# A change to a kernel

A Trainium2 kernel in raw Bass. Each change is traced through the code before it is run; then its result is given, and at the end why.

## The inputs

From the reference program:

~~~python
D_MODEL = 2048
BATCH = 1
SEQ = 256
DEPTH = 2
DEC_BATCH = 8
DEC_SEQ = 8
PAST_LEN = 2048
PAGE_SIZE = 128
N_A_LAYERS = DEPTH // 2
N_B_LAYERS = DEPTH - N_A_LAYERS
HEAD_SIZE_A = 64
N_HEADS_A = D_MODEL // HEAD_SIZE_A
D_DECAY_LORA = max(32, int(round(1.8 * math.sqrt(D_MODEL) / 32)) * 32)
D_AAA_LORA = max(32, int(round(1.8 * math.sqrt(D_MODEL) / 32)) * 32)
HEAD_DIM_B = 128
N_HEADS_B = D_MODEL // HEAD_DIM_B
Q_BLOCK = 128
RMS_EPS = 1e-6
LNX_EPS = 64e-5
kernel_name = "rwkv7_yoco_stickbreaking_step"
_drawn_inputs = setup_inputs
def setup_inputs(seed: int = 0) -> dict:
    key = jax.random.key(seed)
    ks = jax.random.split(key, 32)
    f32 = jnp.float32
    D = D_MODEL
    nrm = lambda i, shape: jax.random.normal(ks[i], shape, f32)
    n_pages = PAST_LEN // PAGE_SIZE
    n_used = DEC_BATCH * n_pages
    n_pool = n_used + max(1, n_used // 4)
    page_table = jax.random.permutation(ks[6], n_pool)[:n_used].reshape(DEC_BATCH, n_pages).astype(jnp.int32)
    return {
        "x_prompt": nrm(0, (BATCH, SEQ, D)),
        "x_sample": nrm(1, (DEC_BATCH, DEC_SEQ, D)),
        "state_shift": nrm(2, (N_A_LAYERS, DEC_BATCH, D)),
        "state_wkv": 0.1 * nrm(3, (N_A_LAYERS, DEC_BATCH, N_HEADS_A, HEAD_SIZE_A, HEAD_SIZE_A)),
        "cache_k": nrm(4, (n_pool, PAGE_SIZE, N_HEADS_B, HEAD_DIM_B)),
        "cache_v": nrm(5, (n_pool, PAGE_SIZE, N_HEADS_B, HEAD_DIM_B)),
        "page_table": page_table,
        "a_norm": 1.0 + 0.02 * nrm(7, (N_A_LAYERS, D)),
        "a_mu": jax.random.uniform(ks[8], (N_A_LAYERS, 6, D), f32),
        "a_w_rkvg": nrm(9, (N_A_LAYERS, 4, D, D)) * D ** -0.5,
        "a_w0": jax.random.uniform(ks[10], (N_A_LAYERS, D), f32, minval=-3.0, maxval=1.0),
        "a_w1": nrm(11, (N_A_LAYERS, D, D_DECAY_LORA)) * D ** -0.5,
        "a_w2": nrm(12, (N_A_LAYERS, D_DECAY_LORA, D)) * 0.1 * D_DECAY_LORA ** -0.5,
        "a_a0": 0.1 * nrm(13, (N_A_LAYERS, D)),
        "a_a1": nrm(14, (N_A_LAYERS, D, D_AAA_LORA)) * D ** -0.5,
        "a_a2": nrm(15, (N_A_LAYERS, D_AAA_LORA, D)) * 0.1 * D_AAA_LORA ** -0.5,
        "a_k_k": 0.85 + 0.05 * nrm(16, (N_A_LAYERS, D)),
        "a_k_a": 1.0 + 0.05 * nrm(17, (N_A_LAYERS, D)),
        "a_r_k": 0.1 * nrm(18, (N_A_LAYERS, N_HEADS_A, HEAD_SIZE_A)),
        "a_lnx_g": 1.0 + 0.02 * nrm(19, (N_A_LAYERS, D)),
        "a_lnx_b": 0.02 * nrm(20, (N_A_LAYERS, D)),
        "a_w_o": nrm(21, (N_A_LAYERS, D, D)) * D ** -0.5,
        "kv_norm": 1.0 + 0.02 * nrm(22, (D,)),
        "w_kv": nrm(23, (D, 2 * D)) * D ** -0.5,
        "b_norm": 1.0 + 0.02 * nrm(24, (N_B_LAYERS, D)),
        "b_w_qg": nrm(25, (N_B_LAYERS, D, 2 * D)) * D ** -0.5,
        "b_logit_bias": jax.random.uniform(ks[28], (N_B_LAYERS, N_HEADS_B), f32, minval=-10.0, maxval=-4.0),
        "b_w_o": nrm(26, (N_B_LAYERS, D, D)) * D ** -0.5,
        "final_norm": 1.0 + 0.02 * nrm(27, (D,)),
    }
def setup_inputs(seed=0):
    import zlib
    import numpy as np
    out = dict(_drawn_inputs(seed))
    spreads = {}
    factors = {'a_w1': 5.793,
     'a_w2': 5.987,
     'a_k_k': 3.556,
     'a_lnx_g': 6.903,
     'a_lnx_b': 6.741,
     'kv_norm': 2.827,
     'b_norm': 8.0,
     'final_norm': 2.828}
    for name, (base, spread) in spreads.items():
        noise = np.random.default_rng([zlib.crc32(name.encode()), seed]).standard_normal(out[name].shape)
        drawn = base * np.exp(spread * noise) if base else spread * noise
        out[name] = __import__('jax').numpy.asarray(drawn.astype(out[name].dtype))
    for name, factor in factors.items():
        out[name] = (out[name] * factor).astype(out[name].dtype)
    return out
~~~

## The kernel

This version passes the check below. Parts that the changes do not touch are left out, as marked.

~~~python
import math
from contextlib import ExitStack
import concourse.bass as bass
from concourse import mybir
F32 = mybir.dt.float32
F32R = mybir.dt.float32r
I32 = mybir.dt.int32
ALU = mybir.AluOpType
ACT = mybir.ActivationFunctionType
P = 128
D = 2048
NM = D // P
SEQ, NB, TS = 256, 8, 8
TOK = SEQ + NB * TS
LORA = 96
NHB, DH = 16, 128
PAGE, NPAGE = 128, 16
L = 64
NCH = SEQ // L
RMS_EPS, LNX_EPS = 1e-6, 64e-5
DECAY = math.exp(-0.5)
SCALE = 1.0 / math.sqrt(DH)
# ... lines 23 to 29 stand in the diff
SPILL = [n for n in PROJ if n not in RESIDUAL] + ["s", "a"]
SP_I = {n: i for i, n in enumerate(SPILL)}
QC = 4
GW = 512
LEAD = 4
class Core:
    pass
def weight_buffers(nc, ctx, c_):
    def sb(name, shape):
        return ctx.enter_context(nc.sbuf_tensor(c_.name(name), shape, F32))
    c_.wraw = sb("wraw", [P, 4, QC, GW])
    c_.stage = sb("stage", [P, 4, TOK])
    c_.sig = sb("sig", [P, 4, TOK])
    c_.xtmp = sb("xtmp", [P, 2, 4, TOK])
    c_.xsq = c_.xtmp[:, 0]
    c_.rs = sb("rs", [P, TOK])
def x_buffers(nc, ctx, c_):
    c_.xhi = ctx.enter_context(nc.sbuf_tensor(c_.name("xhi"), [P, NM, TOK], F32R))
    c_.xlo = ctx.enter_context(nc.sbuf_tensor(c_.name("xlo"), [P, NM, TOK], F32R))
# ... lines 49 to 51 left out
def load_group(c_, sp, n, grp, prior):
    for q in range(4):
        if prior is not None:
            sp.wait_ge(c_.wlo_ready, 4 * prior + q + 1)
        sp.dma_start(c_.wraw[:, q], weight_chunk(c_, n, grp, q)).then_inc(c_.w_in[q], 16)
def store_group(c_, sp, n, grp, g_all, spilled):
    sp.wait_ge(c_.evacuated, 4 * g_all + 4 + LEAD)
    dst = c_.spill[SP_I[PROJ[n]]].rearrange("m p t -> p m t")[:, bass.ds(4 * grp, 4), :]
    sp.dma_start(dst, c_.stage[:]).then_inc(c_.stored, 16)
# ... lines 61 to 74 left out
def pe_projection(c_, pe, n, x_base):
    with pe.Fori(0, 4) as grp:
        g_all = grp + 4 * n
        for q in range(4):
            s = q % 2
            pe.wait_ge(c_.wlo_ready, 4 * g_all + q + 1)
# ... lines 81 to 96 left out
def wait_chunk_used(c_, eng, g_all, q):
    if q < 3:
        eng.wait_ge(c_.chunk_used, 3 * g_all + q + 1)
    else:
        eng.wait_ge(c_.bank_full, 4 * g_all + 4)
# ... lines 102 to 117 left out
    if n is None or PROJ[n] not in GATED:
# ... lines 119 to 123 left out
def dve_evacuate(c_, dve, n, g_all, grp):
# ... lines 125 to 127 left out
    for m in range(4):
# ... lines 129 to 137 left out
        if name in GATED:
            before = 16 * sum(PROJ[i] in GATED for i in range(n))
# ... lines 140 to 158 left out
def act_projection(c_, act, n, prev, roll=None, rolled=None, first=None):
# ... lines 160 to 174 left out
    group(g0, prev, g0 - 1, before_1=last_quarter if rolled is not None else None,
          first=first)
# ... lines 177 to 182 left out
def dve_projection(c_, dve, n, prev, roll=None, rolled=None, source=None, source_now=None, first=None):
# ... lines 184 to 209 left out
def opening(nc, c_, a):
    with ExitStack() as ctx:
        def sb(name, shape, dt=F32):
            return ctx.enter_context(nc.sbuf_tensor(name, shape, dt))
        def sem(name):
            return ctx.enter_context(nc.semaphore(name))
# ... lines 216 to 234 left out
        def quarter(x, q):
            return x[:, 4 * q:4 * q + 4]
# ... lines 237 to 370 left out
    c_.whi = ctx.enter_context(nc.sbuf_tensor(c_.name("whi"), [P, 2, QC, GW], F32R))
    c_.wlo = ctx.enter_context(nc.sbuf_tensor(c_.name("wlo"), [P, 2, QC, GW], F32R))
    c_.psP = ctx.enter_context(nc.psum_tensor(c_.name("psP"), [P, 4, 512], F32))
# ... lines 374 to 407 left out
        self.sem, self.names, self.n, self.seen = sem, {x: i for i, x in enumerate(names)}, len(names), 0
# ... lines 409 to 417 left out
CH = NCH + 1
# ... lines 419 to 434 left out
    while any(place is not None for place, _ in ahead):
# ... lines 436 to 450 left out
class Banks:
# ... lines 452 to 456 left out
    def before(self, name):
        first, out = self.turns.index(name), []
# ... lines 459 to 467 left out
def mask_buffers(nc, ctx, c_):
    def sb(name, shape):
        return ctx.enter_context(nc.sbuf_tensor("rw_" + name, shape, F32))
    c_.masks = ctx.enter_context(nc.semaphore("rw_masks"))
    c_.blk, c_.blkm, c_.I2 = sb("blk", [P, P]), sb("blkm", [P, P]), sb("I2", [P, HS])
    c_.m8 = sb("m8", [P, L])
    c_.mFI, c_.mSI, c_.m3 = sb("mFI", [P, 2, L]), sb("mSI", [P, 2, L]), sb("m3", [P, 3, L])
    c_.keep, c_.mJ = sb("keep", [P, TOK]), sb("mJ", [P, NB // 2])
# ... lines 476 to 525 left out
    c_.n_masks = n[0]
def recurrence(nc, c_, a):
    with ExitStack() as ctx:
        def sem(name):
            return ctx.enter_context(nc.semaphore("rw_" + name))
        def sb(name, shape):
            return ctx.enter_context(nc.sbuf_tensor("rw_" + name, shape, F32))
        F, Q, R = (Stage(nc, ctx, x) for x in "FPR")
# ... lines 534 to 537 left out
        cs, pm, pi, kk, sq, rn, k2, rk, ka = (sb(x, [P, TOK]) for x in
# ... lines 539 to 542 left out
        D, Dt, D2, D2t, D4t, W = (sb(x, [P, CH, L]) for x in ("D", "Dt", "D2", "D2t", "D4t", "W"))
# ... lines 544 to 897 left out
        def _(pe):
# ... lines 899 to 1026 left out
            def run(t):
# ... lines 1028 to 1036 left out
                for name in steps_of("R", "t"):
# ... lines 1038 to 1088 left out
                    else:
# ... lines 1090 to 1109 left out
                        else:
# ... lines 1111 to 1113 left out
                            R.v.wait(pe, f"SA{c}", t)
                            R.t.done(both(ps, [(Vn[j][:, c], rk_[c])]
# ... lines 1116 to 1122 stand in the diff
ZW = P + SEQ
KB = 2
NBLK = NPAGE // KB
# ... lines 1126 to 1132 stand in the diff
AT_LATE = AT_COLS - AT_BIAS
def first_chunk(n):
# ... lines 1135 to 1148 stand in the diff
    if i < 32:
        return CHUNK * i + GAP
    if i < first_chunk(BO):
        return WINDOW + SHARED * (i - 32)
    return ENDING + CHUNK * (i - first_chunk(BO))
def chunk_span(i):
    return SHARED if 32 <= i < first_chunk(BO) else CHUNK
# ... lines 1156 to 1166 stand in the diff
    return SAMPLE + BLOCK * (k + part)
def head_time(h, part=0.0):
    return HEADS + HEAD * (h + part)
def new_time(b, part=0.0):
    return NEWS + NEWLY * (b + part)
# ... lines 1172 to 1175 left out
def trunk(nc, c_, a):
    with ExitStack() as ctx:
        def sb(name, shape, dt=F32):
            return ctx.enter_context(nc.sbuf_tensor("at_" + name, shape, dt))
        def sem(name):
            return ctx.enter_context(nc.semaphore("at_" + name))
        kraw, vraw = sb("kraw", [P, KRING, KB, NHB, PAGE]), sb("vraw", [P, VRING, D])
        stage, xtmp, rs = sb("stage", [P, 4, TOK]), sb("xtmp", [P, 4, TOK]), sb("rs", [P, TOK])
        qS, gS, oN, oS = (sb(x, [P, NHB, NEW]) for x in ("qS", "gS", "oN", "oS"))
# ... lines 1185 to 1187 left out
        pt = sb("pt", [1, NB * NPAGE], I32)
        biasQ = c_.consts[:, 3:4]
        pick = c_.ident[:].rearrange("p (g i q) -> p i g q", g=4, i=4)
        with ExitStack() as ring:
            wraw = ring.enter_context(nc.sbuf_tensor(c_.name("wraw"), [P, 4, QC, GW], F32))
# ... lines 1193 to 1207 stand in the diff
        vn = [sb(f"p_vn{j}", [P, 2, P]) for j in range(3)]
        yp = [sb(f"p_y{j}", [P, SEQ]) for j in range(2)]
# ... lines 1210 to 1213 left out
        pn_z, pn_turn, pn_fin, pn_er = psE[:, 0:NEW], psE[0:NEW, 64:192], psE[:, 192:320], psE[:, 320:448]
        k_in, v_in = [sem(f"k_in{j}") for j in range(2)], [sem(f"v_in{j}") for j in range(2)]
# ... lines 1216 to 1221 stand in the diff
        rc_ready, arg_ready, att_ready = (sem(x) for x in ("rc", "arg", "att"))
        att_turned, st_ready = sem("att_turned"), sem("st")
        o_copied, final_summed, final_out = sem("o_copied"), sem("final_summed"), sem("final_out")
        c_scaled, c_added, c_hi, c_low = (sem(x) for x in ("c_scaled", "c_added", "c_hi", "c_low"))
        n_q, n_vturned, n_vnew = sem("n_q"), sem("n_vturned"), sem("n_vnew")
# ... lines 1227 to 1247 stand in the diff
            return x.rearrange("p (i g q) -> p i g q", i=4, g=4)
        def of_sequence(x, b):
# ... lines 1250 to 1256 left out
        def quarter(x, q):
            return x[:, 4 * q:4 * q + 4]
        block = ctx.enter_context(nc.Block())
        @block.sync
        def _(sp):
            def sample_part(x):
                return c_.spill[SP_I[x]].rearrange("m p t -> p m t")[:, :, SEQ:TOK]
            def page(k, pg):
                return sp.value_load(pt[0:1, bass.ds(NPAGE * (k // NBLK) + KB * (NBLK - 1 - k % NBLK) + pg, 1)])
            def load_chunk(i):
                n, grp, q, g_all = parts(i)
                if i >= 4:
# ... lines 1269 to 1275 stand in the diff
                    sp.wait_ge(scored, k - KRING + 1)
                src = a["cache_k"][bass.ds(page(k, pg), 1), :, :, :].rearrange("o d h s -> (o d) h s")
                sp.dma_start(kraw[:, k % KRING, pg], src).then_inc(k_in[k % 2], 16)
            def load_value(k, pg):
                i = KB * k + pg
                if i >= VRING:
                    sp.wait_ge(valued, i - VRING + 1)
                src = a["cache_v"][bass.ds(page(k, pg), 1), :, :, :].rearrange("o s h d -> (o s) (h d)")
                sp.dma_start(vraw[:, i % VRING], src).then_inc(v_in[k % 2], 16)
# ... lines 1285 to 1302 left out
            def stores():
                for i in range(first_chunk(QP) + 3, first_chunk(BO), 4):
                    n, grp, q, g_all = parts(i)
                    yield evacuation_time(i, 3) + 3.0
                    sp.wait_ge(c_.evacuated, 4 * g_all + 4 + LEAD)
# ... lines 1308 to 1346 stand in the diff
            sp.dma_start(pt[:], a["page_table"].rearrange("(o b) n -> o (b n)", o=1)).then_inc(pt_in, 16)
# ... lines 1348 to 1356 stand in the diff
        def _(pool):
            pool.memset(qp[:], 0.0).then_inc(made, 1)
            def squares(n, j):
                for m in range(12):
                    yield evacuation_time(first_chunk(n) + 4 * (m // 4) + 3, m % 4) + 2.0
                    pool.wait_ge(c_.evacuated, 4 * 4 * n + m + 1 + LEAD)
                    r = c_.resT[:, m]
# ... lines 1364 to 1370 left out
            def queries():
                pool.wait_ge(made, 1)
                for b in range(NB):
                    yield SAMPLE - 4.0 if b == 0 else block_time(NBLK * (b - 1), 1.0)
                    if b == 0:
                        pool.wait_ge(qs_ready, NHB)
                    if b >= 2:
# ... lines 1378 to 1385 stand in the diff
                    yield new_time(b, -0.6)
                    if b >= 2:
                        Nt.wait(pool, "scored", b - 2)
                    pool.tensor_copy(padded(qn[:, b % 2]), by_group(b)).then_inc(n_q, 1)
            def heads():
# ... lines 1391 to 1407 stand in the diff
            act.preload_act_table_set("natural_log_exp_and_others")
            def splits():
                for i in range(NT):
                    yield split_time(i)
                    n, grp, q, g_all = parts(i)
                    act.wait_ge(c_.w_in[q], 16 * g_all + 16)
                    if i >= 2:
                        wait_chunk_used(c_, act, GW0 + (i - 2) // 4, (i - 2) % 4)
                    if i == first_chunk(BO):
# ... lines 1417 to 1423 stand in the diff
                        k = 4 * grp + m
                        act.wait_ge(c_.bank_full, 4 * g_all + m + 1)
                        if m == 0:
                            act.wait_ge(c_.stored, spilled_before(G2) + 16 * grp)
# ... lines 1428 to 1432 left out
            def norm(n, j):
                last = first_chunk(n) + 15
                for m in range(12, NM):
                    yield evacuation_time(last, m % 4) + 0.6
                    act.wait_ge(c_.evacuated, 4 * 4 * n + m + 1 + LEAD)
                    if m >= 14:
                        act.wait_ge(acc_ready, 4 * j + m - 13)
                    act.activation(sq[1 + m % 2], c_.resT[:, m], ACT.Square).then_inc(act_sq, 1)
                yield evacuation_time(last, 3) + 2.5
                act.wait_ge(summed, j + 1)
                act.activation(rs[:], psM[:, 0:TOK], ACT.Ln, bias=c_.consts[:, 0:1], scale=1.0 / D).then_inc(c_.ln_ready, 1)
# ... lines 1444 to 1457 stand in the diff
                    yield block_time(k, 0.42)
# ... lines 1459 to 1471 left out
            def turned():
                for k in range(NK):
# ... lines 1474 to 1477 left out
                    act.activation(st[:, k % 2].rearrange("p t r -> p (t r)"), psT[:, 0:BK], ACT.Copy).then_inc(st_ready, 1)
                    if k % NBLK == NBLK - 1:
# ... lines 1480 to 1484 left out
                        act.activation(osb[:], psO[:], ACT.Copy).then_inc(o_copied, 1)
            def combined():
                for b in range(NB):
                    yield combine_time(b) + 1.0
                    act.wait_ge(c_added, b + 1)
                    act.activation(of_sequence(c_.xhi, SEQ // TS + b), of_sequence(oS, b), ACT.Copy).then_inc(c_hi, 1)
            def news():
                yield NEWS - 3.0
                act.wait_ge(n_vturned, 1)
                act.activation(vnew[:, 0:D // 4], psP[0:NEW, 2], ACT.Copy).then_inc(n_vnew, 1)
                act.activation(vnew[:, D // 4:D // 2], psP[0:NEW, 3], ACT.Copy).then_inc(n_vnew, 1)
                act.wait_ge(n_vturned, 2)
                act.activation(vnew[:, D // 2:3 * D // 4], psP[0:NEW, 2], ACT.Copy).then_inc(n_vnew, 1)
                act.activation(vnew[:, 3 * D // 4:D], psP[0:NEW, 3], ACT.Copy).then_inc(n_vnew, 1)
                for b in range(NB):
                    yield new_time(b, 0.15)
                    Nv.wait(act, "z", b)
                    if b:
                        Na.wait(act, "er", b - 1)
# ... lines 1504 to 1524 left out
            def heads():
                for h in range(NHB):
                    yield head_time(h, 0.4)
                    act.wait_ge(p_vturned, h + 1)
                    if h >= 3:
                        act.wait_ge(p_valued, h - 2)
                    act.activation(vn[h % 3][:].rearrange("p t d -> p (t d)"), psB[:, 0:SEQ], ACT.Copy).then_inc(p_vn, 1)
# ... lines 1532 to 1540 left out
            def heads_weights():
                for h in range(NHB):
# ... lines 1543 to 1549 left out
                    act.activation(attT[:], psA[:, 0:ZW], ACT.Copy).then_inc(p_attT, 1)
            def heads_out():
                for h in range(NHB):
                    yield head_time(h, 2.5)
                    act.wait_ge(p_y, h + 1)
                    act.activation(c_.xhi[:, h, 0:SEQ], yp[h % 2][:], ACT.Copy).then_inc(p_hi, 1)
            def ending():
                for m in range(NM):
# ... lines 1558 to 1563 left out
                    v = VEC["final_norm"] * NM + m
                    act.activation(c_.resT[:, m], c_.resT[:, m], ACT.Copy, scale=c_.vec[:, v:v + 1]).then_inc(y_scaled, 1)
            side_by_side(splits(), gates(), norm(WO, 0), operands(), sample(), turned(), combined(), news(), heads(),
                         heads_weights(), heads_out(), norm(BO, 1), ending())
        @block.vector
# ... lines 1569 to 1575 stand in the diff
            def evacuations():
                for i in range(3, NT, 4):
                    n, grp, q, g_all = parts(i)
                    name = PROJ[n]
                    for m in range(4):
                        yield evacuation_time(i, m) + (1.6 if name == "g2" else 0.0)
                        dve.wait_ge(c_.bank_full, 4 * g_all + m + 1)
                        ps, k = psP[:, m, 0:TOK], 4 * grp + m
                        if name in RESIDUAL:
                            dve.tensor_tensor(c_.resT[:, k], ps, c_.resT[:, k], ALU.add).then_inc(c_.evacuated, 1)
                            continue
                        if name == "q":
                            dve.tensor_scalar(qS[:, k], psP[:, m, SEQ:TOK], SCALE, None, ALU.mult).then_inc(qs_ready, 1)
                        if name == "g2":
                            dve.wait_ge(sig_ready, k + 1)
                            dve.tensor_tensor(stage[:, m], ps, stage[:, m], ALU.mult).then_inc(c_.evacuated, 1)
                            continue
                        if m == 0:
                            dve.wait_ge(c_.stored, spilled_before(n) + 16 * grp)
                        dve.tensor_copy(stage[:, m], ps).then_inc(c_.evacuated, 1)
            def norm(n, j):
                last = first_chunk(n) + 15
                for m in range(12, NM):
                    yield evacuation_time(last, m % 4) + 1.1
                    if m == 12:
                        dve.wait_ge(pool_acc, 12 * (j + 1))
                    else:
# ... lines 1603 to 1626 stand in the diff
                    yield block_time(k, 0.36)
                    dve.wait_ge(scored, k + 1)
# ... lines 1629 to 1642 left out
                    dve.tensor_tensor(z_, z_, w_, ALU.subtract).then_inc(arg_ready, 1)
# ... lines 1644 to 1648 left out
            def combined():
                for b in range(NB):
# ... lines 1651 to 1654 left out
                    dve.tensor_tensor(o, o, of_sequence(gS, b), ALU.mult).then_inc(c_scaled, 1)
# ... lines 1656 to 1659 left out
                    dve.tensor_tensor(of_sequence(c_.xlo, SEQ // TS + b), o, of_sequence(c_.xhi, SEQ // TS + b),
                                      ALU.subtract).then_inc(c_low, 1)
            def news():
                for b in range(NB):
# ... lines 1664 to 1683 left out
                    if b == 0:
                        dve.wait_ge(gs_in, 16)
# ... lines 1686 to 1689 left out
            def heads():
                for h in range(NHB):
                    z_ = zp[h % 3]
                    yield head_time(h, 0.2)
                    dve.wait_ge(p_scored, h + 1)
# ... lines 1695 to 1709 left out
                    dve.tensor_tensor(z_[:], z_[:], rp[:], ALU.subtract).then_inc(p_arg, 1)
            def heads_out():
                for h in range(NHB):
                    yield head_time(h, 2.1)
                    dve.wait_ge(p_valued, h + 1)
                    dve.wait_ge(p_g_in[h % GRING], 16 * (h // GRING + 1))
                    if h >= 2:
                        dve.wait_ge(p_low, h - 1)
                    dve.tensor_tensor(yp[h % 2][:], psB[:, 0:SEQ], G[h % GRING][:], ALU.mult).then_inc(p_y, 1)
                    yield head_time(h, 2.7)
                    dve.wait_ge(p_hi, h + 1)
# ... lines 1721 to 1733 stand in the diff
        def _(pe):
            def projections():
                for i in range(NT):
                    n, grp, q, g_all = parts(i)
                    for m in range(4):
# ... lines 1739 to 1748 stand in the diff
                        if q == 0:
                            pe.wait_ge(c_.evacuated, 4 * g_all + m - 3 + LEAD)
                        for k in range(QC):
# ... lines 1752 to 1757 stand in the diff
                        if q == 3:
                            last.then_inc(c_.bank_full, 1)
                    if q < 3:
                        last.then_inc(c_.chunk_used, 1)
            def norm(n, j):
                yield evacuation_time(first_chunk(n) + 15, 3) + 2.0
                pe.wait_ge(acc_ready, 4 * (j + 1))
                if j:
                    pe.wait_ge(final_out, NB)
# ... lines 1767 to 1782 left out
            def turns():
                for k in range(NK):
# ... lines 1785 to 1804 left out
                    if k % NBLK == NBLK - 1:
                        yield block_time(k, 2.2)
                        pe.wait_ge(o_copied, b + 1)
                        if b == 0:
                            pe.wait_ge(c_.rs_ready, 2)
# ... lines 1810 to 1813 left out
                                             osb[:, i * P:(i + 1) * P], pick[:, i], start=True, stop=True)
                        last.then_inc(final_summed, 1)
# ... lines 1816 to 1822 stand in the diff
                    last = pe.transpose(psP[0:NEW, 2 + h // 4 % 2, P * (h % 4):P * (h % 4) + P], vS[:, h], c_.ident[:])
                    if h % 8 == 7:
                        last.then_inc(n_vturned, 1)
                for b in range(NB):
                    yield new_time(b)
# ... lines 1828 to 1843 left out
                    if b:
                        Na.wait(pe, "osn", b - 1)
# ... lines 1846 to 1849 left out
                    Na.wait(pe, "er", b)
                    Nt.done(pe.matmul(pn_er, er[:], c_.ident[:], start=True, stop=True), "spread")
                    yield new_time(b, 0.78)
                    Na.wait(pe, "osn", b)
                    for i in range(4):
                        last = pe.matmul(pn_fin[:, 32 * i:32 * i + 32].rearrange("p (g q) -> p g q", g=4),
                                         osn[:, i * P:(i + 1) * P], pick[:, i], start=True, stop=True)
# ... lines 1857 to 1868 stand in the diff
                        pe.wait_ge(p_attT, h - 1)
                    pe.matmul(psA[:, 0:P], Q[j][:, 0:P], K[j][:, 0:P], start=True, stop=True)
                    pe.matmul(psA[:, P:ZW], Q[j][:, P:SEQ], K[j][:, 0:SEQ], start=True, stop=True).then_inc(p_scored, 1)
                    yield head_time(h, 0.25)
                    pe.wait_ge(p_v_in[j], times(h))
# ... lines 1874 to 1879 left out
                    last.then_inc(p_vturned, 1)
            def heads_values():
                for h in range(NHB):
                    yield head_time(h, 1.6)
                    pe.wait_ge(p_att, h + 1)
                    pe.wait_ge(p_z, min(h + 2, NHB))
# ... lines 1886 to 1891 left out
                    pe.wait_ge(p_vn, min(h + 2, NHB))
                    pe.matmul(psB[:, 0:P], v[:, 0], attT[:, 0:P], start=True, stop=True)
                    pe.matmul(psB[:, P:SEQ], v[:, 0], attT[:, P:2 * P], start=True, stop=False)
                    pe.matmul(psB[:, P:SEQ], v[:, 1], attT[:, 2 * P:ZW], start=False, stop=True).then_inc(p_valued, 1)
            side_by_side(projections(), norm(WO, 0), sample(), turns(), news(), heads(), heads_values(), norm(BO, 1))
def program(nc, a):
    c_ = Core()
    with ExitStack() as ctx:
        def sb(name, shape, dt=F32):
            return ctx.enter_context(nc.sbuf_tensor(name, shape, dt))
        def sem(name):
            return ctx.enter_context(nc.semaphore(name))
# ... lines 1904 to 1909 left out
        c_.name = name
        c_.W = a["weights"]
        c_.spill = [a["o_" + x] if x in ("kk", "kv") else
                    nc.dram_tensor("spill_" + x, [NM, P, TOK], F32, kind="Internal").ap() for x in SPILL]
        c_.ident = sb("ident", [P, P])
        c_.ones = sb("ones", [P, P])
        c_.consts = sb("consts", [P, 4])
        c_.vec = sb("vec", [P, NM * len(VECS)])
        c_.resT = sb("resT", [P, NM, TOK])
        x_buffers(nc, ctx, c_)
        c_.wlo_ready = sem("wlo_ready")
        c_.whi_ready = sem("whi_ready")
        c_.evacuated = sem("evacuated")
        c_.stored = sem("stored")
        c_.bank_full = sem("bank_full")
        c_.chunk_used = sem("chunk_used")
        c_.sig_ready = sem("sig_ready")
        c_.xtmp_ready = sem("xtmp_ready")
        c_.xhi_ready = sem("xhi_ready")
        c_.x_ready = sem("x_ready")
        c_.ln_ready = sem("ln_ready")
        c_.rs_ready = sem("rs_ready")
        c_.w_in = [sem(f"w_in{q}") for q in range(4)]
# ... lines 1933 to 2008 left out
~~~

## The check

Each version is built for the chip and then run in the instruction-level simulator with its race detector on. The run must end, and the outputs must be finite and agree with the reference within bounds. A version can fail by a data race, a semaphore race, a deadlock, NaN or inf, wrong values, a read of memory that it has not written, or a refusal by the build. The simulator fills memory that was never written with NaN and refuses most reads of bytes that still belong to an earlier tile.

## Change 1, to the kernel above

~~~diff
--- before.py
+++ after.py
@@ -23,7 +23,7 @@
 VECS = ["a_norm", "kv_norm", "b_norm", "final_norm", "mu0", "mu1", "mu2", "mu3", "mu4", "mu5",
         "w0", "a0", "k_k", "k_a", "r_k", "lnx_g", "lnx_b"]
 VEC = {n: i for i, n in enumerate(VECS)}
-PROJ = ["r", "k", "v", "g", "wo", "q", "g2", "kk", "kv", "bo"]
+PROJ = ["r", "k", "v", "g", "wo", "q", "kk", "kv", "g2", "bo"]
 PB = {n: i for i, n in enumerate(PROJ)}
 GATED = ("g", "g2")
 RESIDUAL = ("wo", "bo")
@@ -1116,7 +1116,7 @@
                                           + ([(ST[c - 1][:], ar[:, c, 1])] if c else [])
                                           + [(SA[c][:], rb[c])]), name)
             stages(front, products, run)
-WO, QP, G2, KP, VP, BO = (PB[x] for x in ("wo", "q", "g2", "kk", "kv", "bo"))
+WO, QP, KP, VP, G2, BO = (PB[x] for x in ("wo", "q", "kk", "kv", "g2", "bo"))
 GW0 = 4 * WO
 NT = 16 * (BO - WO + 1)
 MASKED = -1e30
@@ -1126,7 +1126,7 @@
 BK = KB * PAGE
 NEW = NB * TS
 NK = NB * NBLK
-KRING, VRING, GRING = 2, 3, 4
+KRING, VRING, HRING, GRING = 2, 3, 4, 6
 AT_BIASQ, AT_BIAS, AT_MASK = 0, 2, 2 + NHB
 AT_NEW = AT_MASK + ZW
 AT_COLS = AT_NEW + 2 * NEW - TS
@@ -1135,14 +1135,14 @@
     return 16 * (n - WO)
 def parts(i):
     return WO + i // 16, i % 16 // 4, i % 4, GW0 + i // 4
-CHUNK, SHARED = 7.0, 12.7
+CHUNK, SHARED = 7.0, 13.4
 GAP = 10.0
-BLOCK = 12.2
+BLOCK = 12.0
 WINDOW = 32 * CHUNK + GAP
 SAMPLE = WINDOW + 8.0
-HEADS, HEAD = WINDOW + 48 * SHARED + 22.0, 7.6
-NEWS, NEWLY = HEADS + 4.0, 15.0
-ENDING = SAMPLE + BLOCK * (NK + 2.6)
+HEADS, HEAD = WINDOW + 48 * SHARED + 4.0, 7.8
+NEWS, NEWLY = HEADS + 4.0, 12.0
+ENDING = SAMPLE + BLOCK * (NK + 1.8)
 def chunk_time(i):
     if i < 16:
         return CHUNK * i
@@ -1156,11 +1156,19 @@
 def split_time(i):
     first = first_chunk(BO)
     if first <= i < first + 2:
-        return ENDING - 30.0 + 5.0 * (i - first)
+        return head_time(NHB - 1, 2.9) + 2.2 * (i - first)
     return chunk_time(i - 1) + 0.2
+def low_time(i):
+    if i == 16:
+        return evacuation_time(15, 3) + 1.8
+    return split_time(i) + 2.4
 def load_time(i):
     first = first_chunk(BO)
-    return max(split_time(i - 4) + 5.0, ENDING - 50.0 if i >= first else 0.0) + 0.01 * (i % 4)
+    if first <= i < first + 2:
+        return new_time(NB, 0.4) + 0.1 * (i - first)
+    if first + 2 <= i < first + 4:
+        return head_time(NHB - 1, 0.5) + 0.1 * (i - first)
+    return low_time(i - 4) + 2.6 + 0.01 * (i % 4)
 def evacuation_time(i, m):
     return chunk_time(i) + chunk_span(i) * (m + 1) / 4 + 0.3
 def block_time(k, part=0.0):
@@ -1193,15 +1201,15 @@
             whi = ring.enter_context(nc.sbuf_tensor(c_.name("whi"), [P, 2, QC, GW], F32R))
             wlo = ring.enter_context(nc.sbuf_tensor(c_.name("wlo"), [P, 2, QC, GW], F32R))
         kN, vS = sb("kN", [P, NHB, NEW]), sb("vS", [P, NHB, NEW])
-        vnew, qn = sb("vnew", [NEW, D]), sb("qn", [P, 2, 4, 160])
-        z_n, w_n, st_n = sb("z_new", [P, NEW]), sb("w_new", [P, NEW]), sb("st_new", [NEW, P])
-        er, osn = sb("er", [P, P]), sb("o_new", [P, 512])
+        vnew = sb("vnew", [NEW, D])
+        Q, K, V = ([sb(f"p_{x}{j}", [P, SEQ]) for j in range(HRING)] for x in "qkv")
         late = sb("late", [P, AT_LATE])
-        n_cols = 2 * NHB * NEW + D + 2 * 4 * 160 + 2 * NEW + P + P + 512 + AT_LATE
-        sb("pad", [P, 4 * QC * GW - n_cols])
+        z_n, w_n = sb("z_new", [P, NEW]), sb("w_new", [P, NEW])
+        sb("pad", [P, 2 * QC * GW - 3 * HRING * SEQ - AT_LATE - 2 * NEW])
         bias, mask, new_mask = (late[:, x - AT_BIAS:y - AT_BIAS] for x, y in
                                 ((AT_BIAS, AT_MASK), (AT_MASK, AT_NEW), (AT_NEW, AT_COLS)))
-        Q, K, V = ([sb(f"p_{x}{j}", [P, SEQ]) for j in range(2)] for x in "qkv")
+        qn, st_n = sb("qn", [P, 2, 4, 160]), sb("st_new", [NEW, P])
+        er, osn = sb("er", [P, P]), sb("o_new", [P, 512])
         zp = [sb(f"p_z{j}", [P, ZW]) for j in range(3)]
         G = [sb(f"p_g{j}", [P, SEQ]) for j in range(GRING)]
         zadd, wp, rp, attT = (sb("p_" + x, [P, ZW]) for x in ("zadd", "w", "rc", "attT"))
@@ -1216,6 +1224,7 @@
         pt_in, fixed_in, late_in, made = sem("pt_in"), sem("fixed_in"), sem("late_in"), sem("made")
         kn_in, vs_in, gs_in = sem("kn_in"), sem("vs_in"), sem("gs_in")
         pool_sq, pool_acc, act_sq, acc_ready, summed = (sem(x) for x in ("pool_sq", "pool_acc", "act_sq", "acc", "summed"))
+        first_hi, first_x = sem("first_hi"), sem("first_x")
         qs_ready, sig_exp, sig_ln, sig_ready = (sem(x) for x in ("qs_ready", "sig_exp", "sig_ln", "sig_ready"))
         q_ready, scored, valued, z_ready = (sem(x) for x in ("q_ready", "scored", "valued", "z_ready"))
         abs_ready, exp_ready, ln_ready, sp_ready = (sem(x) for x in ("abs", "exp", "ln", "sp"))
@@ -1227,21 +1236,21 @@
         Nt, Na, Nv = (Marks(sem("new_" + x), names.split()) for x, names in
                        (("t", "scored turned valued spread picked"), ("a", "abs exp ln att er st osn"),
                         ("v", "z sp rc arg o gate")))
-        p_q_in, p_k_in, p_v_in = ([sem(f"p_{x}_in{j}") for j in range(2)] for x in "qkv")
+        p_q_in, p_k_in, p_v_in = ([sem(f"p_{x}_in{j}") for j in range(HRING)] for x in "qkv")
         p_g_in = [sem(f"p_g_in{j}") for j in range(GRING)]
         p_scored, p_vturned, p_turned, p_valued = (sem(x) for x in ("p_scored", "p_vturned", "p_turned", "p_valued"))
         p_zadd, p_z, p_sp, p_rc, p_arg, p_y = (sem(x) for x in ("p_zadd", "p_z", "p_sp", "p_rc", "p_arg", "p_y"))
         p_abs, p_exp, p_ln, p_vn, p_att, p_attT = (sem(x) for x in ("p_abs", "p_exp", "p_ln", "p_vn", "p_att", "p_attT"))
         p_hi, p_low = sem("p_hi"), sem("p_low")
-        y_scaled, y_ready, y_stored = sem("y_scaled"), [sem(f"y_ready{q}") for q in range(4)], sem("y_stored")
+        y_scaled, y_normed, y_ready, y_stored = (sem(x) for x in ("y_scaled", "y_normed", "y_ready", "y_stored"))
         acc, sq = xtmp[:, 0], [xtmp[:, 1 + j] for j in range(3)]
         all_split = 4 * (GW0 + 20)
-        kv_done = 4 * (GW0 + 20)
-        kv_out = 4 * (GW0 + 20) + LEAD
+        heads_from = 4 * (GW0 + 20)
+        banks_free = 4 * (GW0 + 20) + LEAD
         def spilled_before(n):
             return 16 * (16 + 4 * (n - QP)) + 1
         def times(h):
-            return 16 * (h // 2 + 1)
+            return 16 * (h // HRING + 1)
         def by_lane(x, b):
             return x[:, :, TS * b:TS * b + TS].rearrange("p (g i) q -> p i g q", i=4)
         def lanes(x):
@@ -1269,7 +1278,9 @@
                     sp.wait_ge(c_.wlo_ready, 4 * GW0 + i - 3)
                 if i == first_chunk(BO):
                     Nv.wait(sp, "gate", NB - 1)
+                elif i == first_chunk(BO) + 2:
                     sp.wait_ge(p_z, NHB)
+                    sp.wait_ge(p_vturned, NHB)
                 sp.dma_start(wraw[:, q], weight_chunk(c_, n, grp, q)).then_inc(c_.w_in[q], 16)
             def load_key(k, pg):
                 if k >= KRING:
@@ -1308,39 +1319,34 @@
                     dst = c_.spill[SP_I[PROJ[n]]].rearrange("m p t -> p m t")[:, 4 * grp:4 * grp + 4, :]
                     sp.dma_start(dst, stage[:]).then_inc(c_.stored, 16)
             def news():
-                yield chunk_time(first_chunk(KP)) + 20.0
-                sp.wait_ge(c_.stored, spilled_before(KP))
-                sp.dma_start(gS[:], sample_part("g2")).then_inc(gs_in, 16)
-                yield split_time(first_chunk(BO) - 1) + 6.0
+                yield low_time(first_chunk(BO) - 1) + 2.6
                 sp.wait_ge(c_.wlo_ready, all_split)
-                sp.wait_ge(c_.stored, spilled_before(VP))
+                sp.wait_ge(c_.stored, spilled_before(G2))
                 sp.dma_start(late[:], a["at_fixed"][:, AT_BIAS:AT_COLS]).then_inc(late_in, 16)
                 sp.dma_start(kN[:], sample_part("kk")).then_inc(kn_in, 16)
-                yield HEADS - 6.0
+                sp.dma_start(vS[:], sample_part("kv")).then_inc(vs_in, 16)
+                yield HEADS + 16.0
                 sp.wait_ge(c_.stored, spilled_before(BO))
-                sp.dma_start(vS[:], sample_part("kv")).then_inc(vs_in, 16)
+                sp.dma_start(gS[:], sample_part("g2")).then_inc(gs_in, 16)
             def heads():
                 for h in range(NHB):
-                    j = h % 2
-                    yield max(head_time(h - 2, 0.3), HEADS - 8.0)
-                    if h == 0:
-                        sp.wait_ge(c_.bank_full, kv_done)
-                        sp.wait_ge(c_.stored, spilled_before(VP))
-                    if h >= 2:
-                        sp.wait_ge(p_scored, h - 1)
+                    j = h % HRING
+                    yield max(head_time(h - HRING, 0.4), low_time(first_chunk(BO) - 1) + 2.7)
+                    if h >= HRING:
+                        sp.wait_ge(p_scored, h - HRING + 1)
+                        sp.wait_ge(p_vturned, h - HRING + 1)
                     sp.dma_start(Q[j][:], c_.spill[SP_I["q"]][h][:, 0:SEQ]).then_inc(p_q_in[j], 16)
                     sp.dma_start(K[j][:], c_.spill[SP_I["kk"]][h][:, 0:SEQ]).then_inc(p_k_in[j], 16)
-                    yield max(head_time(h - 2, 0.5), HEADS - 5.0)
-                    if h == 0:
-                        sp.wait_ge(c_.stored, spilled_before(BO))
-                    if h >= 2:
-                        sp.wait_ge(p_vturned, h - 1)
                     sp.dma_start(V[j][:], c_.spill[SP_I["kv"]][h][:, 0:SEQ]).then_inc(p_v_in[j], 16)
             def gates():
                 for h in range(NHB):
-                    yield max(head_time(h - GRING, 2.5), HEADS - 4.0)
+                    yield max(head_time(h - GRING, 2.3), HEADS + 16.5 if h >= 4 * 3 else HEADS - 1.0)
+                    if h == 0:
+                        sp.wait_ge(c_.bank_full, heads_from)
                     if h >= GRING:
                         sp.wait_ge(p_y, h - GRING + 1)
+                    elif h % 4 == 0:
+                        sp.wait_ge(c_.stored, spilled_before(G2) + 16 * (h // 4 + 1))
                     sp.dma_start(G[h % GRING][:], c_.spill[SP_I["g2"]][h][:, 0:SEQ]).then_inc(p_g_in[h % GRING], 16)
             for i in range(4):
                 load_chunk(i)
@@ -1348,9 +1354,12 @@
             sp.dma_start(c_.consts[:, 2:4], a["at_fixed"][:, AT_BIASQ:AT_BIAS]).then_inc(fixed_in, 16)
             sp.wait_ge(pt_in, 16)
             side_by_side(weights(), pages(), stores(), news(), heads(), gates())
-            for q in range(4):
-                sp.wait_ge(y_ready[q], 1)
-                sp.dma_start(quarter(a["o_y"], q), quarter(c_.resT, q)).then_inc(y_stored, 16)
+            for m0, m1 in ((0, 4), (4, 8), (8, 11), (11, NM)):
+                if m1 < NM:
+                    sp.wait_ge(y_normed, m1)
+                else:
+                    sp.wait_ge(y_ready, 5)
+                sp.dma_start(a["o_y"][:, m0:m1], c_.resT[:, m0:m1]).then_inc(y_stored, 16)
             sp.wait_ge(y_stored, 64)
             sp.wait_ge(c_.stored, spilled_before(BO))
         @block.gpsimd
@@ -1378,8 +1387,8 @@
                         pool.wait_ge(scored, NBLK * (b - 1))
                     pool.tensor_copy(padded(qp[:, b % 2]), by_group(b)).then_inc(q_ready, 1)
             def news():
-                yield split_time(first_chunk(BO) - 1) + 6.0
-                pool.wait_ge(c_.wlo_ready, all_split)
+                yield HEADS - 1.0
+                pool.wait_ge(c_.bank_full, heads_from)
                 pool.memset(qn[:], 0.0).then_inc(made, 1)
                 pool.wait_ge(made, 2)
                 for b in range(NB):
@@ -1391,17 +1400,18 @@
                 for h in range(NHB):
                     yield head_time(h, -0.6)
                     if h == 0:
-                        pool.wait_ge(c_.bank_full, kv_done)
+                        pool.wait_ge(c_.bank_full, heads_from)
                         pool.wait_ge(late_in, 16)
                     else:
                         pool.wait_ge(p_z, h)
                     pool.tensor_tensor(zadd[:], mask, bias[:, h:h + 1].to_broadcast([P, ZW]), ALU.add).then_inc(p_zadd, 1)
             def ending():
-                yield ENDING + 16 * CHUNK + 4.0
-                pool.wait_ge(c_.rs_ready, 3)
-                pool.wait_ge(y_scaled, NM)
-                y = quarter(c_.resT, 3)
-                pool.tensor_tensor(y, y, rs[:].unsqueeze(1).to_broadcast([P, 4, TOK]), ALU.mult).then_inc(y_ready[3], 1)
+                for m in range(11, NM):
+                    yield ENDING + 16 * CHUNK + 5.0
+                    if m == 11:
+                        pool.wait_ge(c_.rs_ready, 3)
+                        pool.wait_ge(y_scaled, NM)
+                    pool.tensor_tensor(c_.resT[:, m], c_.resT[:, m], rs[:], ALU.mult).then_inc(y_ready, 1)
             side_by_side(squares(WO, 0), queries(), news(), heads(), squares(BO, 1), ending())
         @block.scalar
         def _(act):
@@ -1417,7 +1427,7 @@
                         act.wait_ge(p_low, NHB)
                     act.activation(whi[:, i % 2], wraw[:, q], ACT.Copy).then_inc(c_.whi_ready, 1)
             def gates():
-                for i in range(first_chunk(G2) + 3, first_chunk(KP), 4):
+                for i in range(first_chunk(G2) + 3, first_chunk(BO), 4):
                     n, grp, q, g_all = parts(i)
                     for m in range(4):
                         yield evacuation_time(i, m)
@@ -1444,14 +1454,18 @@
                 act.wait_ge(c_.ln_ready, j + 2)
                 act.activation(rs[:], rs[:], ACT.Exp, scale=-0.5).then_inc(c_.rs_ready, 1)
             def operands():
-                for q in range(4):
-                    yield chunk_time(16 + q) - 4.0
-                    act.wait_ge(c_.xtmp_ready, 4 * (16 + q + 1))
-                    act.activation(quarter(c_.xhi, q), xtmp[:], ACT.Copy).then_inc(c_.xhi_ready, 1)
-                for q in range(4):
-                    yield chunk_time(first_chunk(KP) - 3 + q) + 3.6
-                    act.wait_ge(c_.xtmp_ready, 4 * (20 + q + 1))
-                    wait_chunk_used(c_, act, 4 * G2 + 3, q)
+                for j in range(16, 28):
+                    q, before = j % 4, (QP, QP, KP, G2)[j // 4 - 3]
+                    if j == 16:
+                        for m in range(4):
+                            yield chunk_time(16) - 4.5 + 0.6 * m
+                            act.wait_ge(c_.xtmp_ready, 4 * 16 + m + 1)
+                            act.activation(c_.xhi[:, m], xtmp[:, m], ACT.Copy).then_inc(c_.xhi_ready if m == 3 else first_hi, 1)
+                        continue
+                    yield (chunk_time(16 + q) - 4.0 if j < 20 else chunk_time(first_chunk(before) - 3 + q) + 3.6)
+                    act.wait_ge(c_.xtmp_ready, 4 * (j + 1))
+                    if j >= 20:
+                        wait_chunk_used(c_, act, 4 * before - 1, q)
                     act.activation(quarter(c_.xhi, q), xtmp[:], ACT.Copy).then_inc(c_.xhi_ready, 1)
             def sample():
                 for k in range(NK):
@@ -1569,7 +1583,7 @@
         def _(dve):
             def splits():
                 for i in range(NT):
-                    yield split_time(i) + 2.4
+                    yield low_time(i)
                     q = i % 4
                     dve.wait_ge(c_.whi_ready, 4 * GW0 + i + 1)
                     dve.tensor_tensor(wlo[:, i % 2], wraw[:, q], whi[:, i % 2], ALU.subtract).then_inc(c_.wlo_ready, 1)
@@ -1603,24 +1617,34 @@
                         dve.wait_ge(acc_ready, 4 * j + m - 12)
                     dve.wait_ge(act_sq, 4 * j + m - 11)
                     dve.tensor_tensor(acc, acc, sq[1 + m % 2], ALU.add).then_inc(acc_ready, 1)
-            def operand(j, q, gain):
-                if j > 16:
+            def scaled(m, gain):
+                v = VEC[gain] * NM + m
+                dve.scalar_tensor_tensor(out=xtmp[:, m % 4], in0=c_.resT[:, m], scalar=c_.vec[:, v:v + 1], in1=rs[:],
+                                         op0=ALU.mult, op1=ALU.mult).then_inc(c_.xtmp_ready, 1)
+            def operands():
+                for m in range(5):
+                    yield chunk_time(16) - 5.5 + 0.6 * m
+                    if m == 0:
+                        dve.wait_ge(c_.rs_ready, 2)
+                    if m < 4:
+                        scaled(m, "b_norm")
+                    if 1 <= m < 4:
+                        dve.wait_ge(first_hi, m)
+                        dve.tensor_tensor(c_.xlo[:, m - 1], xtmp[:, m - 1], c_.xhi[:, m - 1],
+                                          ALU.subtract).then_inc(first_x, 1)
+                    elif m == 4:
+                        dve.wait_ge(c_.xhi_ready, 17)
+                        dve.tensor_tensor(c_.xlo[:, 3], xtmp[:, 3], c_.xhi[:, 3], ALU.subtract).then_inc(c_.x_ready, 1)
+                for j in range(17, 28):
+                    q, before, gain = j % 4, (QP, QP, KP, G2)[j // 4 - 3], "kv_norm" if 20 <= j < 24 else "b_norm"
+                    yield (chunk_time(16 + q) - 6.0 if j < 20 else chunk_time(first_chunk(before) - 3 + q) + 1.0)
                     dve.wait_ge(c_.x_ready, j)
-                for m in range(4 * q, 4 * q + 4):
-                    v = VEC[gain] * NM + m
-                    dve.scalar_tensor_tensor(out=xtmp[:, m % 4], in0=c_.resT[:, m], scalar=c_.vec[:, v:v + 1], in1=rs[:],
-                                             op0=ALU.mult, op1=ALU.mult).then_inc(c_.xtmp_ready, 1)
-                dve.wait_ge(c_.xhi_ready, j + 1)
-                dve.tensor_tensor(quarter(c_.xlo, q), xtmp[:], quarter(c_.xhi, q), ALU.subtract).then_inc(c_.x_ready, 1)
-            def operands():
-                for q in range(4):
-                    yield chunk_time(16 + q) - 6.0
-                    if q == 0:
-                        dve.wait_ge(c_.rs_ready, 2)
-                    operand(16 + q, q, "b_norm")
-                for q in range(4):
-                    yield chunk_time(first_chunk(KP) - 3 + q) + 1.0
-                    operand(20 + q, q, "kv_norm")
+                    if j == 17:
+                        dve.wait_ge(first_x, 3)
+                    for m in range(4 * q, 4 * q + 4):
+                        scaled(m, gain)
+                    dve.wait_ge(c_.xhi_ready, j + 1)
+                    dve.tensor_tensor(quarter(c_.xlo, q), xtmp[:], quarter(c_.xhi, q), ALU.subtract).then_inc(c_.x_ready, 1)
             def sample():
                 for k in range(NK):
                     z_, w_ = z[:, k % 2], w[:, k % 2]
@@ -1721,13 +1745,12 @@
                     dve.tensor_tensor(c_.xlo[:, h, 0:SEQ], yp[h % 2][:], c_.xhi[:, h, 0:SEQ],
                                       ALU.subtract).then_inc(p_low, 1)
             def ending():
-                for q in range(3):
+                for m in range(11):
                     yield ENDING + 16 * CHUNK + 5.0
-                    dve.wait_ge(c_.rs_ready, 3)
-                    dve.wait_ge(y_scaled, 4 * q + 4)
-                    y = quarter(c_.resT, q)
-                    dve.tensor_tensor(y, y, rs[:].unsqueeze(1).to_broadcast([P, 4, TOK]),
-                                      ALU.mult).then_inc(y_ready[q], 1)
+                    if m == 0:
+                        dve.wait_ge(c_.rs_ready, 3)
+                    dve.wait_ge(y_scaled, m + 1)
+                    dve.tensor_tensor(c_.resT[:, m], c_.resT[:, m], rs[:], ALU.mult).then_inc(y_normed, 1)
             side_by_side(splits(), evacuations(), norm(WO, 0), operands(), sample(), finals(), combined(), news(), heads(),
                          heads_out(), norm(BO, 1), ending())
         @block.tensor
@@ -1739,10 +1762,8 @@
                         yield chunk_time(i) + chunk_span(i) * m / 4
                         if m == 0:
                             pe.wait_ge(c_.wlo_ready, 4 * GW0 + i + 1)
-                            if n in (QP, G2):
-                                pe.wait_ge(c_.x_ready, 16 + q + 1)
-                            elif n in (KP, VP):
-                                pe.wait_ge(c_.x_ready, 20 + q + 1)
+                            if n in (QP, KP, VP, G2) and i != 16:
+                                pe.wait_ge(c_.x_ready, {QP: 16, KP: 20, VP: 20, G2: 24}[n] + q + 1)
                             elif i == first_chunk(BO):
                                 pe.wait_ge(p_low, NHB)
                                 pe.wait_ge(c_low, NB)
@@ -1752,6 +1773,8 @@
                             kc = QC * q + k
                             wh, wl = (x[:, i % 2, k, m * P:(m + 1) * P] for x in (whi, wlo))
                             out = psP[:, m, 0:TOK]
+                            if i == 16 and m == 0:
+                                pe.wait_ge(first_x if k < 3 else c_.x_ready, k + 1 if k < 3 else 17)
                             pe.matmul(out, wh, c_.xhi[:, kc, :], start=(kc == 0), stop=False)
                             pe.matmul(out, wh, c_.xlo[:, kc, :], start=False, stop=False)
                             last = pe.matmul(out, wl, c_.xhi[:, kc, :], start=False, stop=(kc == NM - 1))
@@ -1816,7 +1839,7 @@
             def news():
                 yield NEWS - 5.0
                 pe.wait_ge(vs_in, 16)
-                pe.wait_ge(c_.evacuated, kv_out)
+                pe.wait_ge(c_.evacuated, banks_free)
                 for h in range(NHB):
                     if h == 8:
                         pe.wait_ge(n_vnew, 2)
@@ -1857,12 +1880,12 @@
                     Nt.done(last, "picked")
             def heads():
                 for h in range(NHB):
-                    j = h % 2
+                    j = h % HRING
                     yield head_time(h)
                     pe.wait_ge(p_q_in[j], times(h))
                     pe.wait_ge(p_k_in[j], times(h))
                     if h == 0:
-                        pe.wait_ge(c_.evacuated, kv_out)
+                        pe.wait_ge(c_.evacuated, banks_free)
                     if h:
                         pe.wait_ge(p_z, h)
                     if h >= 2:
~~~

### Trace

1. Hunks in order.
- PROJ: g2 moves behind kv, so WO..BO = 4,5,6,7,8,9 with KP=6, VP=7, G2=8.
- Constants: HRING=4, GRING=6; SHARED, BLOCK, HEADS, NEWLY and ENDING are retimed.
- Times: `low_time` is new; `load_time` gets its own branches for chunks 80-83 and `split_time` alters for chunks 80 and 81.
- SBUF overlay: Q/K/V rings, `late`, z_n, w_n lie over wraw; qn, st_n, er, osn lie over whi.
- Semaphores: first_hi, first_x, y_normed are new; y_ready becomes one semaphore; p_q/k/v_in are HRING long.
- SP: load_chunk, news, heads, gates and the final stores. Pool: qn memset and the ending.
- ACT: gates range and operands 16-27. DVE: low splits, operands, ending. PE: x_ready counts, first_x, `h % HRING`.

2. Overlay size. wraw is 4*4*512 = 8192 columns, 2048 per slot. kN 1024 + vS 1024 fill slot 0 and vnew 2048 fills slot 1. Q and K, 4*256 each, fill slot 2. V 1024, late, z_n, w_n and pad fill slot 3. AT_LATE = 522-2 = 520, so pad = 4096-3072-520-128 = 376, which is positive. Next come qn 1280 + st_n 128 + er 128 + osn 512 = 2048, exactly whi slot 0. zp 1152, G 1536, zadd/wp/rp/attT 1536, vn 768 and yp 512 bring this part to 7552 of the 8192 columns of whi and wlo. There is no negative shape and no visible overflow.

3. Are Q/K/V written before wraw is free? `heads()` for h=0 has no wait of its own. It yields low_time(79)+2.7; SP `news()` yields low_time(79)+2.6 and there issues `sp.wait_ge(c_.wlo_ready, all_split)`, 4*36 = 144, the count after chunk 79. The same step waits spilled_before(G2) = 16*28+1, so q, kk and kv are in DRAM. SP executes these waits before the h=0 loads. The single stage buffer keeps one store in flight, because each group waits for all earlier stores, so the count is not filled by a later DMA. The Trainium skill warns of that case for DMAs sharing a semaphore.

4. Ring reuse. h=4 uses slot 0 and waits p_scored 1 and p_vturned 1; h=15 uses slot 3 and waits 12 for both. `times(h)` gives 16 for h=0..3 and 64 for h=12..15. PE uses `j = h % HRING`. Reads and refills agree.

5. Reload of wraw for BO. Chunk 80 waits `Nv.wait(sp, "gate", NB - 1)`; that gate comes after the news reads of kN, vS, vnew, z_n, w_n and new_mask. Chunk 81 follows on SP. Chunk 82 waits p_z 16, which covers Q, K and Pool's reads of bias and mask, and p_vturned 16, which covers V. Slot 3 follows on the same queue.

6. Does BO's whi[0] overwrite qn, er or osn too early? ACT's split 80 waits only p_low 16 in the printed branch, but also `c_.w_in[q]` for chunk 80, loaded only after the last gate. That orders qn, st_n, er and osn. p_low 16 covers zp, G, attT, vn and yp.

7. First writes over whi and wlo. Pool's qn memset, Pool's zadd and SP's G loads each wait bank_full 144, the last G2 matmul. The rest of that region follows PE work behind `evacuated` 148. Every old reader has finished.

8. Do gate loads read g2 before it is stored? h=0 waits spilled_before(G2)+16 and h=4 waits +32. From h=6 the branch waits only p_y. h=6 yields head_time(0,2.3) = HEADS+17.9, and h=8 HEADS+33.5; SP news at HEADS+16 has already waited spilled_before(BO). Groups 2 and 3 are closed by that SP wait. The last store yields HEADS-0.7, after the six gates at HEADS-1; those need only bank_full and groups 0 and 1, so SP does not block its own store.

9. Operands. `(QP,QP,KP,G2)[j//4-3]` gives QP for j=16..19, KP for 20..23, G2 for 24..27. For j=24, ACT waits chunk_used of group 31, VP's last, and q=3 waits bank_full 128. xlo is written after xhi_ready, so both overwrites follow the readers. PE's G2 waits x_ready 25..28, and the gain is b_norm again; rs still holds the WO norm.

10. Split j=16. ACT increments first_hi three times and xhi_ready to 17. DVE makes xlo 0..2 with first_x, and xlo 3 with x_ready 17. PE chunk 16 at m=0 waits first_x 1,2,3 then x_ready 17 before matmuls k=0..3. DVE j=17 waits x_ready 17 and first_x 3 before rewriting xtmp; ACT's reads were covered by first_hi and xhi_ready 17. WO's readers of xhi end before rs_ready 2. The counts are exact.

11. Delayed low split 16. ACT fills whi at 105.2 and DVE subtracts at 114.1; chunk 20's load yields 116.7 and waits for that wlo_ready. PE uses chunk 16 at 122. The chain is consistent.

12. Deadlock by queue order. At G2's operands DVE blocks on xhi_ready from chunk_time+1.0 until ACT at +3.6. For q=0 that is WINDOW+389.6 to 392.2, block phases 31.80 to 32.02; for q=3, 35.15 to 35.37. Printed pairs: DVE 0.36 to ACT 0.42 does not lie inside the last window. The later phases of `sample()` are left out, so a pair inside the first window cannot be excluded.

13. PE's news holds from NEWS-5 for ACT's copies at NEWS-3, block phase 53.18 to 53.35. The block's scores feed DVE at 0.36, outside it; the times in `turns()` are left out. The wait on gs_in in DVE news also has its yield left out; gS is loaded at HEADS+16. No printed line closes a cycle.

14. G2 evacuation. ACT waits spilled_before(G2)+16*grp before writing stage, DVE waits sig_ready k+1, and the store waits `evacuated`. The gates range 64+3..79 covers all four groups.

15. Ending. DVE does m=0..10 and y_normed reaches 11; Pool does 11..15 and y_ready reaches 5. SP waits 4, 8, 11 and 5; four stores give y_stored 64. Pool reads SBUF only, which the Trainium skill's GPSIMD page requires, since that engine cannot reach PSUM.

16. Packing of a["weights"] is left out; whether it follows PROJ is not shown.

17. Weighing: no fault is established. Residual risks are the unseen phases of steps 12 and 13, which would give a deadlock, and the unseen packing. The riskiest new access is the Q/K/V load over wraw, closed by SP's `sp.wait_ge(c_.wlo_ready, all_split)`. A pass is forecast.

Verdict before the run: it passes the check (chance of passing: 67 in 100).

### Result

The version passed the check. It also gave the right result on a Trainium2 chip.

## Why change 1 passed

A near version failed with a data race:

~~~text
RaceCondition: Single-core race (core 0)
READ(at_p_k0) without proper synchronization with prior op WRITE(at_p_k0) that updates at_p_k_in0 to 48, but this READ only waited on at_p_k_in0 >= 32. The prior op is SDMA packets on HWDGE queue of SP (qSPDynamicHW) engines 0,1,2,3,4,5,6,7,8,9,10,11,12,13,14,15 (#606 on engine 0).
Prior Instruction I-14835 :  SP DMACopy out=[dt.float32@at_p_k0_set:[[256, 128], [1, 256]]] in=[dt.float32@o_kk_set+327680:[[320, 128], [1, 256]]] queue=qSPDynamicHW mode=Copy oob_is_err=True cce_op=AluOpType.bypass single_packet=False ant_dge_precooked=True  update:S[at_p_k_in0]+=16
[cut]
~~~

From that version to this one:

~~~diff
--- before.py
+++ after.py
@@ -1881,5 +1881,5 @@
             def heads():
                 for h in range(NHB):
-                    j = h % 2
+                    j = h % HRING
                     yield head_time(h)
                     pe.wait_ge(p_q_in[j], times(h))
~~~

The easiest place to break is the Q/K/V ring, now four deep. SP fills slot `h % HRING`, and `times(h)` is `16 * (h // HRING + 1)`. PE must use the same modulus, and `j = h % HRING` in PE's `heads()` makes it so. SP refills a slot only after `sp.wait_ge(p_scored, h - HRING + 1)` and the same count on `p_vturned`.

The near version kept `j = h % 2` on PE. The blamed write reads `o_kk` at offset 327680 = 8 * 128 * 320, so it is head 8's key load. It goes into `p_k0` and raises `p_k_in0` to 48. It waits for `p_scored` 5, which covers heads 0 to 4. With modulus 2, head 6 also reads slot 0, and `times(6)` is 32, the count in the message. Head 4 has that count too, but `p_scored` 5 orders its read before the refill, so the racing read is likely head 6's, which nothing orders against it.

With `h % HRING`, head 6 reads slot 2. Slot 0 is then read only by heads 0, 4, 8 and 12, each covered by its wait. The rule comes from the code's counts and the message. The near version would also give wrong keys, already at heads 2 and 3, which it reads from slots 0 and 1 (the run stopped at the race, so no values were compared).

The trace in hindsight. The forecast was right. Step 4 decided it: it checked the refill counts, `times(h)` and PE's `j = h % HRING`, exactly the place the near version breaks. Recounted, h=15 waits 12 and heads 12 to 15 wait 64. These numbers of steps 2, 8, 11, 12 and 13 recount correctly too: 7552 columns, pad 376, HEADS+17.9 and HEADS-0.7, 114.1, phases 31.80 to 32.02 and 53.18 to 53.35. Step 8 is false in one point: only the gate loads of h=0 to 3 yield at HEADS-1, while h=4 yields HEADS+2.3 and h=5 HEADS+10.1, after the last store; its conclusion that SP does not block its own store stands. Steps 12 and 13 left deadlock open because phases of `sample()` and `turns()` are left out, and step 16 left the weight packing open. The passing run settles these for the simulator, and the chip's right result agrees. No second fault was named.

To carry over. When a ring of buffers is deepened, check that producer and consumer use the same modulus for the slot and for the semaphore's expected count, and that the refill wait covers every reader of that slot.
